# A change to a kernel

A Trainium2 kernel in raw Bass. Each change is traced through the code before it is run; then its result is given, and at the end why.

## The inputs

From the reference program:

~~~python
D_MODEL = 1024
BATCH = 1
SEQ = 256
DEPTH = 2
LRU_WIDTH = D_MODEL // 2
LRU_HEADS = 8
LRU_HEAD_DIM = LRU_WIDTH // LRU_HEADS
CONV_WIDTH = 4
LRU_C = 8.0
RWKV_WIDTH = D_MODEL // 2
RWKV_HEAD_DIM = 64
RWKV_HEADS = RWKV_WIDTH // RWKV_HEAD_DIM
DECAY_LORA = 64
AAA_LORA = 64
GATE_LORA = 128
RWKV_IN = 3 * RWKV_WIDTH + DECAY_LORA + AAA_LORA + GATE_LORA
EVEN_IN = 2 * LRU_WIDTH + RWKV_IN
GN_EPS = 64e-5
DIFF_HEAD_DIM = 64
DIFF_HEADS = D_MODEL // (2 * DIFF_HEAD_DIM)
DIFF_V_DIM = 2 * DIFF_HEAD_DIM
QKV_DIM = 2 * DIFF_HEADS * 2 * DIFF_HEAD_DIM + DIFF_HEADS * DIFF_V_DIM
ROPE_DIM = DIFF_HEAD_DIM // 4
ROPE_THETA = 500000.0
Q_BLOCK = 128
FFN_DIM = 2816
N_EXPERTS = 8
TOP_K = 2
EXPERT_DIM = 3584
RMS_EPS = 1e-6
F32 = jnp.float32
GRID_W = 64
CTX_LEN = 256
QBLK = 128
ROPE_THETA_2 = 10000.0
EPS = 1e-6
POOL_GROUPS = 4
POOL_CH = 64
POOL_DIM = POOL_GROUPS * POOL_CH
POOL_WINDOWS = (2, 4, 8, 16)
HEAD_DIM = 64
GQA_HEADS = 12
GQA_KV_HEADS = 4
MLA_HEADS = 8
MLA_V = 64
def setup_inputs(seed=0):
    out = dict(first_inputs(seed))
    for name, value in second_inputs(seed + 1).items():
        if name != "x":
            out[name + "_2"] = value
    return out
def setup_inputs(seed=0):
    import zlib
    import numpy as np
    out = dict(_drawn_inputs(seed))
    spreads = {}
    factors = {'e_gate_a_b': 8.0,
     'e_gate_x_b': 8.0,
     'e_k_k': 4.963,
     'e_k_a': 2.825,
     'e_gn_w': 3.714,
     'e_gn_b': 3.824,
     'o_k_norm': 3.162,
     'o_lambda_q1': 2.693,
     'o_subln': 3.998,
     'ctx_2': 3.295,
     'l0_ada_b_2': 4.057,
     'l0_norm_mix_2': 5.975,
     'l0_norm_ffn_2': 2.684,
     'l0_pool_scale_2': 5.824,
     'l0_q_gain_2': 8.0,
     'l0_k_gain_2': 8.0,
     'l1_ada_b_2': 4.533,
     'l1_norm_mix_2': 8.0,
     'l1_norm_ffn_2': 2.964,
     'l1_mla_q_a_gain_2': 8.0,
     'l1_mla_kv_a_gain_2': 8.0,
     'l1_mla_w_uq_2': 4.619,
     'l1_mla_q_gain_2': 8.0,
     'l1_mla_k_gain_2': 8.0,
     'l1_na_q_gain_2': 8.0,
     'l1_na_k_gain_2': 8.0,
     'l1_na_rpb_2': 40.765}
    for name, (base, spread) in spreads.items():
        noise = np.random.default_rng([zlib.crc32(name.encode()), seed]).standard_normal(out[name].shape)
        drawn = base * np.exp(spread * noise) if base else spread * noise
        out[name] = jnp.asarray(drawn.astype(out[name].dtype))
    for name, factor in factors.items():
        out[name] = (out[name] * factor).astype(out[name].dtype)
    return out
~~~

## The kernel

This version passes the check below. Parts that the changes do not touch are left out, as marked.

~~~python
import math
import numpy as np
import concourse.bass as bass
from concourse import mybir
from contextlib import ExitStack
P = 128
D = 1024
KD = D // P
T = 256
NT = T // P
F_FFN = 2816
N_EXP = 8
F_EXP = 3584
RING = 4
SLOT = 3 * D
FBLK = 128
NB_FFN = F_FFN // FBLK
# ... lines 18 to 26 left out
COLS = 384
# ... lines 28 to 37 left out
FIRST = {}
# ... lines 39 to 77 left out
def program(nc, x_in, ctx_in, pos_in, pack_in, const_in, band_in, bias_in, stream_in, out):
# ... lines 79 to 85 left out
    MUL, ADD, SUB, MAX, MIN = ALU.mult, ALU.add, ALU.subtract, ALU.max, ALU.min
    ctx = ExitStack()
    with ctx:
        def sb(name, cols, dt=f32):
            return ctx.enter_context(nc.sbuf_tensor(name, [P, cols], dt))
# ... lines 91 to 97 left out
        small = sb("small", 768)
        ARENA = (nc.sbuf_usable_end - 16512) // 4 - (RING * SLOT + 2 * NT * D + N_PACK + N_CONST + 192 + 64 + 768) - 40
        with nc.sbuf_tensor("arena", [P, ARENA], f32) as arena:
            pass
        PARTS0 = 10240
        LOW = 6144
        r_low = sb("r_low", LOW, f32r)
        r_mid = sb("r_mid", PARTS0 - LOW, f32r)
        r_high = sb("r_high", 29696 - PARTS0, f32r)
        psum = ctx.enter_context(nc.psum_tensor("psum", [P, 8, 512], f32))
        sems = {}
        def sem(name):
            if name not in sems:
                sems[name] = ctx.enter_context(nc.semaphore(name))
            return sems[name]
# ... lines 113 to 120 left out
        def parts(o, n, spec, **kw):
            base, tile = (0, r_low) if o < LOW else (LOW, r_mid) if o < PARTS0 else (PARTS0, r_high)
            v = tile[:, o - base:o - base + n]
            return v.rearrange(spec, **kw)
        def vec(name, i=0, n=1):
            o = PACK[name][0] + i
            return pack[:, o:o + n]
# ... lines 128 to 135 left out
        x_tm = x[:, :].rearrange("p (j d) -> p j d", j=NT)
# ... lines 137 to 162 left out
        ss, ctx_rstd = sm("ss", 4), sm("ctx_rstd", 2)
        scT = sm("scT", 16)
# ... lines 165 to 175 left out
        def squares_act(act):
            act.activation(eps_root, eps_col, ACT.Sqrt)
            for j in range(NT):
# ... lines 179 to 181 left out
                act.activation(xn[:, j, :], x_tm[:, j, :], ACT.Square, accum_out=ss[:, j:j + 1]).then_inc(sem("x_squares"), 1)
# ... lines 183 to 229 left out
        def rows_lo_dve(dve, src, gain, hi, lo, hi_name, hi0, lo_name, filler, rstd_ctx=None):
            rstd = tokens_root_dve(dve, NT if rstd_ctx is None else 2 * NT)
            dve.tensor_scalar(rows_tm[:, 0, :], src[:, 0, :], rstd[:, 0:1], None, MUL)
            step(dve, dve.tensor_scalar(rows_tm[:, 1, :], src[:, 1, :], rstd[:, 1:2], None, MUL), "norm_xn")
            if rstd_ctx is not None:
                step(dve, dve.tensor_copy(rstd_ctx, rstd[:, NT:2 * NT]), "dve_step")
            filler()
            for half in range(2):
                dve.wait_ge(sem(hi_name), hi0 + half + 1)
                for c in range(4 * half, 4 * half + 4):
                    ins = dve.scalar_tensor_tensor(lo[:, c, :], chunk_ps(c), gain(c), hi[:, c, :].bitcast(f32), MUL, SUB)
                if half or lo_name == "px_lo":
                    ins.then_inc(sem(lo_name), 1)
            dve.sem_inc(sem("norm_half"), 1)
            dve.sem_inc(sem("norm_hT"), 1)
# ... lines 245 to 249 left out
        def idle_pe(pe, n, bank=7):
# ... lines 251 to 260 left out
        O_SPLIT = 11264
        w_hi, w_lo = [parts(O_SPLIT + i * 4 * D, 4 * D, "p (b n) -> p b n", b=2) for i in range(2)]
        d_hi, d_lo = [parts(O_SPLIT + (8 + 4 * i) * D, 4 * D, "p (b n) -> p b n", b=4)
                      for i in range(2)]
        x_hi, x_lo = [parts(o, 2048, "p (k t) -> p k t", k=KD) for o in (0, 27648)]
        def blocks(name, n, bank, o, ready, used, hi, lo):
            def pair(at):
# ... lines 268 to 274 stand in the diff
            return (nb - 4) // RING, 2 + (nb - 4) // RING * RING
        def gate_up_pe(pe, f, at, i):
# ... lines 277 to 293 stand in the diff
            pe.wait_ge(sem(s + "_h"), blk + 1)
            pe.wait_ge(f["used"][r], turn + 1)
            for j in range(tiles):
                for hf in range(2):
                    dst = psum[:, f["bank"] - 2 * tiles + 2 * j + hf, :]
                    hi, lo = [d[:, i % 4, hf * 512:(hf + 1) * 512] for d in (d_hi, d_lo)]
                    h_hi, h_lo = f["h_hi"][:, b, j * P:(j + 1) * P], f["h_lo"][:, b, j * P:(j + 1) * P]
                    pe.matmul(dst, h_hi, hi, start=first, stop=False)
                    pe.matmul(dst, h_hi, lo, start=False, stop=False)
                    ins = pe.matmul(dst, h_lo, hi, start=False, stop=last)
# ... lines 304 to 306 left out
        def blocks_pe(pe, f, ph, t0, b0, nb, spread):
            def gu(i, it=0):
                gate_up_pe(pe, f, place(ph, t0, b0, i, it), i)
            def dn(i, it=0):
                down_pe(pe, f, place(ph, t0, b0, i, it), i, i == 0, i == nb - 1, i == nb - 1)
            loops, tail = turns(nb)
            gu(0)
            gu(1)
            dn(0)
            with pe.Fori(0, loops) as it:
                for u in range(RING):
                    gu(2 + u, it)
                    dn(1 + u, it)
            for i in range(tail, nb):
                gu(i)
                dn(i - 1)
                if spread and i == tail + 1:
                    spread()
            dn(nb - 1)
        def split_act(act, f, at, i):
            r, turn, blk = at
            act.wait_ge(f["ready"][r], turn * 16 + 16)
            for part in range(2):
                act.activation(w_hi[:, i % 2, part * D:part * D + D], slot_of[r][:, part * D:part * D + D], ACT.Copy)\
                   .then_inc(sem(f["name"] + "_w_hi"), 1)
            if i >= 4 or f.get("ahead"):
                act.wait_ge(sem(f["name"] + "_dn"), blk - 3 + f.get("ahead", 0))
            act.activation(d_hi[:, i % 4, :], slot_of[r][:, 2 * D:3 * D], ACT.Copy).then_inc(sem(f["name"] + "_w_hi"), 1)
# ... lines 335 to 344 stand in the diff
            def stage(i, it=0):
                silu_act(act, f, at(i, it), i)
# ... lines 347 to 356 left out
        def split_dve(dve, f, at, i, first=0, end=3):
            r, turn, blk = at
            for part in range(first, end):
                o = part * D
                hi, lo = [w[:, i % 2, o:o + D] if part < 2 else d[:, i % 4, :] for w, d in ((w_hi, d_hi), (w_lo, d_lo))]
                dve.wait_ge(sem(f["name"] + "_w_hi"), blk * 3 + (part + 1))
                ins = dve.tensor_tensor(lo, slot_of[r][:, o:o + D], hi.bitcast(f32), SUB)
                if part == 1:
                    ins.then_inc(sem(f["name"] + "_w_lo"), 1)
                elif part == 2:
                    ins.then_inc(f["used"][r], 1)
# ... lines 368 to 379 stand in the diff
                return place(ph, t0, b0, i, it)
            def stage(i, it=0):
# ... lines 382 to 390 left out
            for i in range(tail, nb):
                stage(i)
# ... lines 393 to 404 stand in the diff
            if gain:
                rows_hi_act(act, k, gain, x_hi, "x_hi")
            else:
                act.wait_ge(sem("norm_tr"), 4 * k + 4)
                ffn_x_hi_act(act, swiglu, 0, k + 1)
            split_act(act, swiglu, ffn_at(name, q, 1), 1)
            blocks_act(act, swiglu, n0 % RING, n0 // RING, q * NB_FFN, NB_FFN)
        def first_split_dve(dve, name, q):
            split_dve(dve, swiglu, ffn_at(name, q, 0), 0, 0, 2)
        def ffn_norm_dve(dve, k, q, name, src, gain, shift):
            norm_dve(dve, k, src, gain, shift, 0, lambda: first_split_dve(dve, name, q), rooted=True)
        def ffn_x_hi_act(act, f, cond, ready=None):
            for half in range(2):
# ... lines 418 to 420 left out
                act.activation(f["x_hi"][:, ks, :], hT[:, ks, T * cond:T * cond + T], ACT.Copy).then_inc(sem("x_hi"), 1)
        def ffn_x_lo_dve(dve, f, q, cond):
            for half in range(2):
                ks = slice(4 * half, 4 * half + 4)
                dve.wait_ge(sem("x_hi"), 2 * q + half + 1)
                ins = dve.tensor_tensor(f["x_lo"][:, ks, :], hT[:, ks, T * cond:T * cond + T],
                                        f["x_hi"][:, ks, :].bitcast(f32), SUB)
            ins.then_inc(sem("x_lo"), 1)
        def ffn_dve(dve, q, name, spread=None, meanwhile=None):
            n0 = FIRST[name]
            split_dve(dve, swiglu, ffn_at(name, q, 0), 0, 2, 3)
            split_dve(dve, swiglu, ffn_at(name, q, 1), 1)
            if meanwhile:
                meanwhile()
            blocks_dve(dve, swiglu, n0 % RING, n0 // RING, q * NB_FFN, NB_FFN, spread)
        def add_tokens(dve, q, dst, scale_row=None, tmp=None, name="rms_in"):
            for j in range(NT):
                for hf in range(2):
                    if 2 * j + hf < 2 * NT - 1:
                        out_tile_dve(dve)
                    else:
                        dve.wait_ge(sem("ffn_dn"), (q + 1) * NB_FFN)
                    add_half_dve(dve, dst, j, hf, 0, scale_row, tmp, name if hf or name != "rms_in" else "dve_step")
        def out_tile_pe(pe, n0, lhs, j, first, last):
# ... lines 445 to 458 left out
        def out_proj_pe(pe, n0, lhs, tiles):
            for t, j in enumerate(tiles):
                out_tile_pe(pe, n0, lambda k: lhs[:, k, :], j, t == 0, t + 1 == len(tiles))
# ... lines 462 to 475 left out
        def add_tile_dve(dve, dst, j, src, scale_row=None, tmp=None):
# ... lines 477 to 480 left out
        def out_x_dve(dve, n0, scale_row=None, tmp=None, bank=0, halves=True):
            for j in range(NT):
                for hf in range(2):
                    if hf == 0 and (halves or j + 1 < NT):
                        out_tile_dve(dve)
                    elif j + 1 == NT:
                        slot_used(dve, n0 + 2)
                    add_half_dve(dve, x_tm, j, hf, bank, scale_row, tmp, "rms_in" if hf else "dve_step")
        ADA_0 = [0, 1, 4, 6, 10, 11, ADA_SLOTS - ADA_LATE, ADA_SLOTS]
        ADA_SPLIT = ADA_0[3]
        COND_AT = 32 - 2
        cond_z = [ar(o, KD * 62, "p (k n) -> p k n", k=KD) for o in (29200, 25600)]
# ... lines 493 to 499 stand in the diff
            step(dve, dve.tensor_copy(z[:, :, COND_AT:COND_AT + 2], scT.rearrange("p (k n) -> p k n", k=KD)), "ada_z")
        def ada_slot(l, s):
# ... lines 502 to 530 left out
        def ada_mods_dve(dve, l):
            dve.wait_ge(sem("ada_tr"), l + 1)
            b = vec(f"l{l}_ada_b_2", 0, 48).unsqueeze(2).to_broadcast([P, 48, 2])
# ... lines 534 to 538 left out
            for which in range(2):
                g = vec(f"l{l}_norm_{('mix', 'ffn')[which]}_2", 0, 8)
# ... lines 541 to 655 left out
        def lru_dve(dve):
# ... lines 657 to 659 left out
            for c in range(4):
                S(dve.tensor_scalar(u1[:, c, :], pj[:, c, 1:257], vec("e_conv_w", c), vec("e_conv_b", c), MUL, ADD))
            for n in range(1, 4):
                for c in range(4):
                    S(dve.scalar_tensor_tensor(u1[:, c, :], pj[:, c, 1 + n:257 + n], vec("e_conv_w", 4 * n + c),
# ... lines 665 to 686 left out
        def lru_pe(pe):
            pe.wait_ge(sem("lru_dve"), 2)
            for q, name in enumerate(("gate_a", "gate_x")):
# ... lines 690 to 698 stand in the diff
                                         bias=vec(b, c))
            ins.then_inc(sem("lru_act"), 1)
            act.wait_ge(sem("lru_dve"), 3)
            act.activation(u4, u2, ACT.Exp)
# ... lines 703 to 707 left out
        def shift_dve(dve, c0, c1, name):
            for c in range(c0, c1):
                step(dve, dve.scalar_tensor_tensor(ps[:, c, :], pj[:, 8 + c, 3:259], vec("e_shift_mu", c), ps[:, c, :],
# ... lines 711 to 718 left out
        def rwkv_in_dve(dve):
# ... lines 720 to 728 left out
            for c in range(4):
                S(dve.scalar_tensor_tensor(t5[:, c, :], k[:, c, :], vec("e_k_k", c),
# ... lines 731 to 736 left out
            S(dve.tensor_tensor(t2, t4, t2, SUB), "rw_dve")
            dve.wait_ge(sem("rw_act"), RW_A)
            S(dve.tensor_tensor(t1, t1, k, MUL))
            for c in range(4):
                S(dve.scalar_tensor_tensor(nrm[:, c, :], r[:, c, :], vec("e_r_k", c), t1[:, c, :], MUL, MUL),
# ... lines 742 to 754 left out
        def rwkv_keys_act(act):
            act.wait_ge(sem("rw_dve"), RW_K)
            for c in range(4):
                ins = act.activation(nrm[:, c, :], ps[:, 4 + c, :], ACT.Square, scale=vec("e_k_k", c))
# ... lines 759 to 762 left out
               .then_inc(sem("rw_act"), 1)
        def rwkv_in_act(act):
# ... lines 765 to 771 stand in the diff
                                         bias=vec(b, c))
                if q == 0:
# ... lines 774 to 780 stand in the diff
            act.activation(gg, psum[:, 4:6, :].rearrange("p b (c t) -> p (b c) t", c=2), ACT.Copy)\
               .then_inc(sem("rw_act"), 1)
            act.wait_ge(sem("rw_dve"), RW_CUM)
            act.activation(t2, t2, ACT.Exp)
            step(act, act.activation(t6, t4, ACT.Exp), "act_step")
            act.activation(t4, t4, ACT.Exp, scale=-1.0).then_inc(sem("rw_act"), 1)
# ... lines 787 to 795 left out
        def rwkv_in_pe(pe):
# ... lines 797 to 801 left out
            for c in range(4):
                at = (c % 2) * T
                pe.matmul(psum[:, c // 2, at:at + T], w2a2[0:64, c * P:(c + 1) * P], arena[0:64, 0:256],
# ... lines 805 to 817 stand in the diff
            head_sum_pe(pe)
            ada_pe(pe, 0, ADA_0[2], ADA_0[3])
# ... lines 820 to 1046 left out
        def rwkv_out_pe(pe):
# ... lines 1048 to 1052 left out
            n0 = FIRST["e_out"]
            def part(k, j):
# ... lines 1055 to 1099 left out
        def split_proj(tag, name, widths, tiles, n, hi, lo, x, piece0, done, turn=0, mm0=0):
# ... lines 1101 to 1107 left out
        def piece_act(act, f, i):
            src, hi, lo = piece(f, i)
# ... lines 1110 to 1117 left out
        def piece_dve(dve, f, i):
            src, hi, lo = piece(f, i)
            dve.wait_ge(sem("piece_hi"), f["piece0"] + i + 1)
            dve.tensor_tensor(lo, src, hi.bitcast(f32), SUB).then_inc(sem("piece_lo"), 1)
# ... lines 1122 to 1143 left out
        def split_proj_pe(pe, f):
            for s, w in enumerate(f["widths"]):
                if s >= 2:
                    pe.wait_ge(sem(f["tag"] + "_ev"), s - 1)
                for half in range(2):
# ... lines 1149 to 1153 left out
                    for j in range(f["tiles"][s]):
                        dst = psum[:, 4 * ((s + f["turn"]) % 2) + j, 0:w]
                        for k in range(KD // 2):
                            hi, lo = f["hi"][:, b, k * w:(k + 1) * w], f["lo"][:, b, k * w:(k + 1) * w]
# ... lines 1158 to 1161 left out
                    ins.then_inc(w_used[(f["n0"] + s) % RING] if half else sem("piece_mm"), 1)
# ... lines 1163 to 1228 left out
        def diff_cols_act(act):
# ... lines 1230 to 1232 left out
            act.activation(lam2, lam2, ACT.Exp).then_inc(sem("df_sin"), 1)
        def diff_dve(dve):
# ... lines 1235 to 1239 left out
            for s in range(N_QKV):
                for i in next_pieces(qkv_split, s):
                    piece_dve(dve, qkv_split, i)
                if s in (2, 3, 5, 6):
                    part, j = s // 4, (s + 1) % 3 % 2
# ... lines 1245 to 1332 left out
        def diff_pe(pe):
            split_proj_pe(pe, qkv_split)
            for part in range(2):
                pe.wait_ge(sem("df_rope"), part + 1)
                pe.wait_ge(sem("qkv_ev"), N_QKV - 1 + part)
# ... lines 1338 to 1396 left out
        gts = sm("gts", 4)
# ... lines 1398 to 1410 left out
        before = ar(8960, P)
# ... lines 1412 to 1463 left out
        def moe_gate_up_pe(pe, at):
            r, turn, pair = at
            for k in range(KD):
                if k == 0:
                    pe.wait_ge(sem("moe_w_lo"), 3 * pair + 2)
                elif k == 4:
                    pe.wait_ge(sem("moe_w_lo"), 3 * pair + 3)
                hi, lo = [steps_of(w[:, 0, :], k) for w in (wp_hi, wp_lo)]
# ... lines 1472 to 1477 left out
        def moe_transpose_pe(pe, at, p, chunks=(), ctx_parts=()):
# ... lines 1479 to 1493 left out
        def moe_down_pe(pe, at, p):
            r, turn, pair = at
            pe.wait_ge(sem("moe_h"), pair + 1)
            pe.wait_ge(e_used[r + 1], turn + 1)
            for h in range(2):
                for hf in range(2):
                    dst = psum[:, 4 + hf, :]
                    hi, lo = [d[:, 2 * (p % 2) + h, hf * 512:(hf + 1) * 512] for d in (d_hi, d_lo)]
# ... lines 1502 to 1573 left out
        def moe_split_act(act, at, p, first=0, end=6, free=True):
            r, turn, pair = at
            for q in range(first, end):
# ... lines 1577 to 1581 left out
                if q < 4:
                    if free:
                        act.wait_ge(sem("moe_gu"), 4 * pair + (q - 3))
                    dst = steps_of(wp_hi[:, 0, :], 2 * q, 2)
                else:
                    act.wait_ge(sem("moe_dn"), 2 * pair + (q - 7 + AHEAD))
                    dst = d_hi[:, 2 * (p % 2) + q - 4, :]
                act.activation(dst, src, ACT.Copy).then_inc(sem("moe_w_hi"), 1)
        def moe_stage_act(act, at, nxt, p, chunks=(), ctx_parts=(), out=None, xe_next=False):
# ... lines 1591 to 1593 left out
            act.activation(e_silu.rearrange("p (b n) -> p b n", b=2), gate_up[:, :, 0, :], ACT.Silu).then_inc(sem("moe_silu"), 1)
# ... lines 1595 to 1602 left out
            for src, k in zip(spare, chunks):
                act.activation(xe[:, k, :], src, ACT.Copy, scale=vec("o_ln_ffn", k))
# ... lines 1605 to 1616 left out
        def moe_act(act):
            for c in range(KD):
# ... lines 1619 to 1622 left out
                ins = act.activation(hT[:, c, 0:T], chunk_ps(c), ACT.Copy, scale=vec("o_ln_ffn", c))
            ins.then_inc(sem("norm_act"), 1)
            for j in range(NT):
                act.activation(rows_hi(j), xn[:, j, :].rearrange("p (k e) -> p k e", k=KD), ACT.Copy)\
# ... lines 1627 to 1633 stand in the diff
            moe_split_act(act, moe_at(0, 0), 0, 3, 6, False)
            moe_stage_act(act, moe_at(0, 0), moe_at(0, 1), 0)
            def visit(v, more):
# ... lines 1637 to 1649 left out
        def visit_col(v, j):
            return bass.ds(v * NT + j, 1) if not isinstance(v, int) else slice(v * NT + j, v * NT + j + 1)
# ... lines 1652 to 1658 left out
        def moe_xe_dve(dve, v):
            dve.wait_ge(sem("moe_gather"), 2 * v + 1)
            gain = vec("o_ln_ffn", 0, 4).unsqueeze(2).to_broadcast([P, 4, CAP])
# ... lines 1662 to 1666 left out
            dve.tensor_tensor(xe_lo, xe, xe_hi.bitcast(f32), SUB).then_inc(sem("moe_xe"), 1)
        def moe_split_dve(dve, at, p, first=0, end=6):
            r, turn, pair = at
            for q in range(first, end):
                src = piece_of(r, q)
                hi, lo = [steps_of(w[:, 0, :], 2 * q, 2) if q < 4 else d[:, 2 * (p % 2) + q - 4, :]
                          for w, d in ((wp_hi, d_hi), (wp_lo, d_lo))]
                dve.wait_ge(sem("moe_w_hi"), 6 * pair + (q + 1))
                ins = dve.tensor_tensor(lo, src, hi.bitcast(f32), SUB)
# ... lines 1676 to 1679 left out
        def moe_stage_dve(dve, at, nxt, p, out=None, xe_next=None):
# ... lines 1681 to 1685 left out
            if xe_next is not None:
                dve.wait_ge(sem("moe_xe_hi"), xe_next + 2)
                dve.tensor_tensor(xe_lo, xe, xe_hi.bitcast(f32), SUB).then_inc(sem("moe_xe"), 1)
# ... lines 1689 to 1707 left out
        def moe_rows_lo_dve(dve, j):
            dve.wait_ge(sem("moe_rows_hi"), j + 1)
            hi = rows_hi(j).bitcast(f32)
            step(dve, dve.tensor_tensor(xn_lo[:, j, :].rearrange("p (k e) -> p k e", k=KD),
                                        xn[:, j, :].rearrange("p (k e) -> p k e", k=KD), hi, SUB), "dve_step")
        def moe_plan_dve(dve):
# ... lines 1714 to 1732 left out
            for j in range(NT):
                S(dve.tensor_tensor(gts[:, 2 + j:3 + j], top[:, 8 * j + 1:8 * j + 2], top[:, 8 * j:8 * j + 1], SUB),
# ... lines 1735 to 1747 left out
            moe_split_dve(dve, moe_at(0, 0), 0, 2, 3)
        def moe_weights_dve(dve):
# ... lines 1750 to 1756 stand in the diff
            for j in range(NT):
                S(dve.tensor_scalar(oneh, iota8, topf[:, 2 * j + 1:2 * j + 2], gts[:, j:j + 1], ALU.is_equal, MUL))
                S(dve.tensor_scalar(wgt[:, :, j], iota8, topf[:, 2 * j:2 * j + 1], gts[:, 2 + j:3 + j],
# ... lines 1760 to 1764 left out
        def moe_more_visits_dve(dve):
# ... lines 1766 to 1769 left out
            S(dve.tensor_tensor(rank, rank, over, SUB))
# ... lines 1771 to 1833 left out
        def spread_out_dve(dve, q, dst, bank=6):
            dve.wait_ge(sem("spread_ps"), q + 1)
            step(dve, dve.tensor_copy(dst, psum[:, bank:bank + 2, :].rearrange("p b n -> p (b n)")), "spread_ev")
        def spread_dve(dve, q, layer, idx, cond, dst, diag, bank=6):
            spread_diag_dve(dve, layer, idx, cond, diag)
            spread_out_dve(dve, q, dst, bank)
        def spread_pe(pe, q, diag, bank=6):
            pe.wait_ge(sem("spread_diag"), q + 1)
            for b in range(2):
                ins = pe.matmul(psum[:, bank + b, :], cst("ones"), diag[:, 512 * b:512 * b + 512], start=True, stop=True)
            ins.then_inc(sem("spread_ps"), 1)
# ... lines 1845 to 1974 left out
        def l0_piece_act(act, i):
            src, hi, lo = l0_piece(i)
# ... lines 1977 to 1981 left out
        def l0_piece_dve(dve, i):
            src, hi, lo = l0_piece(i)
            dve.wait_ge(sem("piece_hi"), L0_PIECE0 + i + 1)
            dve.tensor_tensor(lo, src, hi.bitcast(f32), SUB).then_inc(sem("piece_lo"), 1)
        def l0_lo_dve(dve, cond, ks, turn):
            dve.wait_ge(sem("l0_x_hi"), turn)
            hi, lo = l0_x[cond]
# ... lines 1989 to 2010 left out
        def l0_unit_pe(pe, u):
# ... lines 2012 to 2016 left out
            for half in range(2):
                i = 2 * q + half
                pe.wait_ge(sem("piece_lo"), L0_PIECE0 + i + 1)
                for j in range(NT):
                    dst = psum[:, l0_bank(q, cond) + j, 0:COLS]
                    tk = slice(j * P, (j + 1) * P)
                    for k in range(KD // 2):
                        kk = half * (KD // 2) + k
                        hi, lo = [t[:, i % 4, k * COLS:(k + 1) * COLS] for t in (l0_hi, l0_lo)]
# ... lines 2026 to 2153 left out
        def l0_dve(dve):
# ... lines 2155 to 2173 left out
            for m in range(2):
                for c in range(2):
                    S(dve.tensor_scalar(mixT[c][:, m * T:m * T + T], psum[:, 3 + m, c * T:c * T + T],
                                        vec("l0_pool_scale_2", c), None, MUL), "pool_yev" if m * c else "dve_step")
# ... lines 2178 to 2183 left out
            def add_x(j):
                add_tile_dve(dve, x_tm, j, psum[:, 2 * j:2 * j + 2, :].rearrange("p b n -> p (b n)"), gB[0], gtmp)
            def ahead():
                split_dve(dve, swiglu, ffn_at("l0_ffn", 1, 0), 0)
# ... lines 2188 to 2192 left out
            norm_dve(dve, 5, xc_tm, lambda c: ge(0, 1, 1, c), lambda c: mod[0][:, 24 + c, 1:2], T, ahead, True, bank=4)
            ffn_x_lo_dve(dve, pair[0], 1, 1)
            split_dve(dve, swiglu, ffn_at("l0_ffn", 1, 1), 1)
# ... lines 2196 to 2199 left out
        def axial_dve(dve, v, groups, width, name, j, half, scratch):
# ... lines 2201 to 2203 left out
            cos, sin = [tab[:, f, :, :].unsqueeze(1).to_broadcast([P, groups, 2, half]) for f in range(2)]
            tmp = [scratch[:, 2 * i * n:2 * (i + 1) * n].rearrange("p (g a d) -> p g a d", g=groups, a=2) for i in range(2)]
# ... lines 2206 to 2216 stand in the diff
                else:
                    spread_diag_dve(dve, layer, 5, cond, fdiag)
# ... lines 2219 to 2225 stand in the diff
        ctx_fm = ar(27648, 2048, "p (k t) -> p k t", k=KD)
        def pair_at(i):
            n0 = FIRST["l0_ffn"]
            return place(n0 % RING, n0 // RING, NB_FFN, i, 0)
# ... lines 2230 to 2236 left out
        def pair_pe(pe):
            pe.wait_ge(sem("x_lo"), 2)
            for i in range(N_PAIR):
                half = i // NB_FFN
                if i == NB_FFN:
                    pe.wait_ge(sem("x_lo"), 3)
                gate_up_pe(pe, pair[half], pair_at(i), i)
# ... lines 2244 to 2252 left out
                if i == NB_FFN + 1:
                    pe.wait_ge(sem("pair_sum"), 1)
                if i:
                    b = (i - 1) % NB_FFN
                    down_pe(pe, pair[0], pair_at(i - 1), i - 1, b == 0, b == NB_FFN - 1)
                if i in (2, NB_FFN + 2):
                    if half:
                        pe.wait_ge(sem("pair_ev"), KD)
                    spread_pe(pe, 2 + half, fdiag)
            down_pe(pe, pair[1], pair_at(N_PAIR - 1), N_PAIR - 1, False, True)
        def pair_act(act):
            split_act(act, swiglu, pair_at(0), 0)
# ... lines 2265 to 2269 left out
            for i in range(N_PAIR):
# ... lines 2271 to 2286 left out
                if i == CTX_TURN + KD:
                    act.wait_ge(sem("pair_ev"), 2 * KD)
                    act.activation(x_hi, ctx_fm, ACT.Copy).then_inc(sem("px_hi"), 1)
# ... lines 2290 to 2303 left out
        def pair_dve(dve):
            for i in range(N_PAIR):
                half = i // NB_FFN
                hidden_dve(dve, swiglu, pair_at(i), i)
                if i == NB_FFN:
                    dve.wait_ge(sem("ffn_dn"), 2 * NB_FFN)
# ... lines 2310 to 2321 left out
                if i == CTX_TURN + KD:
                    dve.wait_ge(sem("px_hi"), 3)
                    dve.tensor_tensor(x_lo, ctx_fm, x_hi.bitcast(f32), SUB).then_inc(sem("px_lo"), 1)
# ... lines 2325 to 2333 left out
        l1_hi, l1_lo = [[parts(o, 2 * HALF, "p (b n) -> p b n", b=2) for o in at] for at in ((14976, 21120), (18048, 24192))]
        l1_x = ((low[:, :, T:2 * T], low[:, :, 0:T]), (x_hi, x_lo))
# ... lines 2336 to 2371 left out
        def l1_piece_act(act, i):
            src, hi, lo = l1_piece(i)
# ... lines 2374 to 2380 stand in the diff
            elif i == 10:
                act.wait_ge(sem("piece_mm"), N_QKV + 1)
# ... lines 2383 to 2385 left out
        def l1_piece_dve(dve, i):
            src, hi, lo = l1_piece(i)
            dve.wait_ge(sem("piece_hi"), L1_PIECE0 + i + 1)
            dve.tensor_tensor(lo, src, hi.bitcast(f32), SUB).then_inc(sem("piece_lo"), 1)
        def l1_unit_pe(pe, u):
# ... lines 2391 to 2393 left out
            for half in range(2):
                i = i0 + half
                pe.wait_ge(sem("piece_lo"), L1_PIECE0 + i + 1)
                src, hi, lo = l1_piece(i)
                for j in range(NT):
                    dst = psum[:, bank + j, 0:w]
                    tk = slice(j * P, (j + 1) * P)
                    for k in range(KD // 2):
# ... lines 2402 to 2404 left out
                        pe.matmul(dst, xh[:, kk, tk], lo[:, kw], start=False, stop=False)
# ... lines 2406 to 2610 left out
        def l1_dve(dve):
# ... lines 2612 to 2627 left out
            dve.wait_ge(sem("ffn_dn"), 3 * NB_FFN)
# ... lines 2629 to 2684 left out
        def _(sp):
# ... lines 2686 to 2727 left out
            with sp.Fori(N_EXP - 1, n_visits) as v:
                expert = sp.value_load(plan_i[0:1, bass.ds(v + 1, 1)], min_val=0, max_val=N_EXP - 1)
# ... lines 2730 to 2738 left out
            n0 = FIRST["l1_in"]
            g0 = n0 // RING + 1
# ... lines 2741 to 2744 left out
            for n in [*range(g0 * RING, n0 + 4), n0 + 6, n0 + 7, n0 + 4, n0 + 5, *range(n0 + 8, (g0 + 2) * RING)]:
# ... lines 2746 to 2756 left out
        def _(pe):
# ... lines 2758 to 2767 left out
            rwkv_out_pe(pe)
            ada_pe(pe, 0, ADA_0[6], ADA_0[7])
# ... lines 2770 to 2776 stand in the diff
            diff_pe(pe)
            idle_pe(pe, 3, 5)
# ... lines 2779 to 2788 left out
        def _(act):
# ... lines 2790 to 2792 left out
            act.activation(lexp, lz, ACT.Exp, scale=-1.0).then_inc(sem("lru_act"), 1)
# ... lines 2794 to 2805 left out
            ffn_act(act, 1, 0, "e_ffn", lambda c: vec("e_ln_ffn", c))
# ... lines 2807 to 2817 left out
            ffn_act(act, 7, 3, "l1_ffn")
        @block.vector
# ... lines 2820 to 2826 stand in the diff
            lru_dve(dve)
            ctx_squares_dve(dve)
            rwkv_keys_dve(dve)
            rwkv_in_dve(dve)
            rwkv_dve(dve)
            rwkv_out_dve(dve)
# ... lines 2833 to 2839 stand in the diff
                        lambda: first_pieces_dve(dve, qkv_split, 0, 1))
            dve.wait_ge(sem("ctx_in"), 32)
            diff_dve(dve)
            norm_dve(dve, 3, x_tm, lambda c: vec("o_ln_ffn", c), None, 0, None, rooted=True, shared=True)
            moe_dve(dve)
            norm_dve(dve, 4, x_tm, lambda c: ge(0, 0, 0, c), lambda c: mod[0][:, c, 0:1], 0,
# ... lines 2846 to 2849 left out
            gated_ffn_dve(dve, 5, 7, 3, 1, 0, x_tm, "l1_ffn")
def constants():
# ... lines 2852 to 2873 left out
    for g, w in enumerate((2, 4, 8, 16)):
        lo, hi = np.clip(tok - w // 2, 0, T), np.clip(tok - w // 2 + w, 0, T)
        src = np.arange(T)[:, None]
        band[g] = ((src >= lo) & (src < hi)) / (hi - lo).astype(np.float32) - (src == tok)
# ... lines 2878 to 2905 left out
def stream(i):
    w = np.zeros((N_STREAM, P, SLOT), np.float32)
    def columns(n0, m, widths, nk):
        at = 0
# ... lines 2910 to 2912 left out
    def rows(n0, m):
        for s in range(3):
            part = m[3 * s * P:min(3 * s + 3, KD) * P]
# ... lines 2916 to 2982 left out
~~~

## The check

Each version is built for the chip and then run in the instruction-level simulator with its race detector on. The run must end, and the outputs must be finite and agree with the reference within bounds. A version can fail by a data race, a semaphore race, a deadlock, NaN or inf, wrong values, a read of memory that it has not written, or a refusal by the build. The simulator fills memory that was never written with NaN and refuses most reads of bytes that still belong to an earlier tile. The race detector takes semaphore waits and drains, with what follows from them, as order. Queue order serves between TensorE's matmuls and transposes, except in the row-tile case below; on another engine it does not order a compute instruction's write after an earlier compute instruction's read, whatever the distance. It also counts as data races, when nothing orders them, two engines on one PSUM bank and 32-partition quadrant, reads included; two matmuls from different row tiles of one tiling mode into one bank and quadrant; and two Pool instructions in which different Q7 cores both read or both write the same 16 partitions, the cores being counted from each operand's start partition. A wait on an engine's compute instruction covers its earlier compute instructions. Most reads of SBUF or PSUM bytes last written under another tensor's name are refused, padding included.

## Change 1, to the kernel above

~~~diff
--- before.py
+++ after.py
@@ -268,7 +268,7 @@
                 return ar(at, 2 * n, "p (b t) -> p b t", b=2)
             h_hi, h_lo = [parts(PARTS0 + 2 * n * i, 2 * n, "p (b t) -> p b t", b=2) for i in range(2)]
             return {"name": name, "n": n, "bank": bank, "ready": ready, "used": used, "x_hi": hi, "x_lo": lo,
-                    "silu": pair(o), "h": pair(o + 2 * n), "h_hi": h_hi, "h_lo": h_lo}
+                    "x_both": None, "silu": pair(o), "sums": pair(o + 2 * n), "h_hi": h_hi, "h_lo": h_lo}
         def place(ph, t0, b0, i, it):
             return (ph + i) % RING, it + (t0 + (ph + i) // RING), it * RING + (b0 + i)
         def turns(nb):
@@ -277,17 +277,20 @@
             r, turn, blk = at
             s, n, b = f["name"], f["n"], i % 2
             pe.wait_ge(sem(s + "_w_lo"), blk + 1)
-            if i >= 2:
-                pe.wait_ge(sem(s + "_h"), blk - 1)
+            if i >= 1:
+                pe.wait_ge(sem(s + "_sum"), 2 * blk)
             for part in range(2):
+                dst = psum[:, f["bank"] + part, 0:2 * n]
                 for k in range(KD):
                     o = part * D + k * P
-                    dst = psum[:, f["bank"] + b, part * n:part * n + n]
                     hi, lo = w_hi[:, b, o:o + P], w_lo[:, b, o:o + P]
-                    pe.matmul(dst, hi, f["x_hi"][:, k, :], start=(k == 0), stop=False)
-                    pe.matmul(dst, hi, f["x_lo"][:, k, :], start=False, stop=False)
-                    ins = pe.matmul(dst, lo, f["x_hi"][:, k, :], start=False, stop=(k == KD - 1))
-            ins.then_inc(sem(s + "_gu"), 1)
+                    if f["x_both"]:
+                        pe.matmul(dst, hi, f["x_both"](k), start=(k == 0), stop=False)
+                    else:
+                        pe.matmul(dst[:, 0:n], hi, f["x_hi"][:, k, :], start=(k == 0), stop=False)
+                        pe.matmul(dst[:, n:2 * n], hi, f["x_lo"][:, k, :], start=False, stop=False)
+                    ins = pe.matmul(dst[:, n:2 * n], lo, f["x_hi"][:, k, :], start=False, stop=(k == KD - 1))
+                ins.then_inc(sem(s + "_gu"), 1)
         def down_pe(pe, f, at, i, first, last, marks=False):
             r, turn, blk = at
             s, b, tiles = f["name"], i % 2, f["n"] // P
@@ -335,10 +338,14 @@
         def silu_act(act, f, at, i):
             r, turn, blk = at
             s, b = f["name"], i % 2
-            act.wait_ge(sem(s + "_gu"), blk + 1)
-            if i >= 2:
-                act.wait_ge(sem(s + "_h"), blk - 1)
-            act.activation(f["silu"][:, b, :], psum[:, f["bank"] + b, 0:f["n"]], ACT.Silu).then_inc(sem(s + "_silu"), 1)
+            if i >= 1:
+                act.wait_ge(sem(s + "_h"), blk)
+            for part in range(2):
+                act.wait_ge(sem(s + "_gu"), 2 * blk + (part + 1))
+                act.activation(f["sums"][:, part, :], psum[:, f["bank"] + part, 0:f["n"]], ACT.Copy)\
+                   .then_inc(sem(s + "_half"), 1)
+            act.wait_ge(sem(s + "_sum"), 2 * blk + 1)
+            act.activation(f["silu"][:, b, :], f["sums"][:, 0, :], ACT.Silu).then_inc(sem(s + "_silu"), 1)
         def blocks_act(act, f, ph, t0, b0, nb):
             def at(i, it=0):
                 return place(ph, t0, b0, i, it)
@@ -368,12 +375,17 @@
         def hidden_dve(dve, f, at, i):
             r, turn, blk = at
             s, n, b = f["name"], f["n"], i % 2
+            for part in range(2):
+                dve.wait_ge(sem(s + "_half"), 2 * blk + (part + 1))
+                dve.tensor_tensor(f["sums"][:, part, :], f["sums"][:, part, :], psum[:, f["bank"] + part, n:2 * n], ADD)\
+                   .then_inc(sem(s + "_sum"), 1)
+            up = f["sums"][:, 1, :]
             dve.wait_ge(sem(s + "_silu"), blk + 1)
-            up = psum[:, f["bank"] + b, n:2 * n]
-            dve.tensor_tensor(f["h"][:, b, :], f["silu"][:, b, :], up, MUL)
-            dve.tensor_tensor(f["h_hi"][:, b, :], f["silu"][:, b, :], up, MUL).then_inc(sem(s + "_h_hi"), 1)
+            dve.wait_ge(sem(s + "_sum"), 2 * blk + 2)
+            dve.tensor_tensor(f["h_hi"][:, b, :], f["silu"][:, b, :], up, MUL)
+            dve.tensor_tensor(up, f["silu"][:, b, :], up, MUL).then_inc(sem(s + "_h_hi"), 1)
             dve.wait_ge(sem(s + "_h_hi"), blk + 1)
-            dve.tensor_tensor(f["h_lo"][:, b, :], f["h"][:, b, :], f["h_hi"][:, b, :].bitcast(f32), SUB)\
+            dve.tensor_tensor(f["h_lo"][:, b, :], up, f["h_hi"][:, b, :].bitcast(f32), SUB)\
                .then_inc(sem(s + "_h"), 1)
         def blocks_dve(dve, f, ph, t0, b0, nb, spread):
             def at(i, it=0):
@@ -393,12 +405,19 @@
                 if spread and i - tail in (0, 1):
                     spread(i - tail)
         swiglu = blocks("ffn", T, 4, O_W, w_ready, w_used, x_hi, x_lo)
+        def x_rows(at, per_k):
+            def both(k):
+                return bass.AP(tensor=r_low, offset=T * k, ap=[[LOW, P], [at + (per_k - T) * k, 2], [1, T]])
+            return both
+        e_swiglu = dict(swiglu, x_lo=parts(4096, 2048, "p (k t) -> p k t", k=KD), x_both=x_rows(4096, T))
+        l1_swiglu = dict(swiglu, x_lo=parts(2048, 4096, "p (k t) -> p k t", k=KD)[:, :, T:2 * T],
+                         x_both=x_rows(2048 + T, 2 * T))
         def ffn_at(name, q, i):
             return place(FIRST[name] % RING, FIRST[name] // RING, q * NB_FFN, i, 0)
-        def ffn_pe(pe, q, name, spread=None):
+        def ffn_pe(pe, f, q, name, spread=None):
             n0 = FIRST[name]
             pe.wait_ge(sem("x_lo"), q + 1)
-            blocks_pe(pe, swiglu, n0 % RING, n0 // RING, q * NB_FFN, NB_FFN, spread)
+            blocks_pe(pe, f, n0 % RING, n0 // RING, q * NB_FFN, NB_FFN, spread)
         def ffn_act(act, k, q, name, gain=None):
             n0 = FIRST[name]
             split_act(act, swiglu, ffn_at(name, q, 0), 0)
@@ -493,7 +512,7 @@
         ada_rows = [mat("gate_a")[:, 0:COLS], ar(27648, COLS)]
         def ada_act(act):
             act.wait_ge(sem("head_in"), 32)
-            act.activation(scT, vec("cond", 0, 16), ACT.Silu).then_inc(sem("ada_silu"), 1)
+            act.activation(scT, vec("cond", 0, 16), ACT.Silu).then_inc(sem("small_act"), 1)
         def ada_z_dve(dve, l):
             z = cond_z[l]
             step(dve, dve.memset(z, 0.0), "dve_step")
@@ -690,9 +709,9 @@
                 for c in range(4):
                     ins = pe.matmul(psum[:, 4 + 2 * q + c // 2, (c % 2) * T:(c % 2) * T + T],
                                     mat(name)[:, c * P:(c + 1) * P], u1[:, c, :], start=True, stop=True)
-            ins.then_inc(sem("lru_gates"), 1)
+            ins.then_inc(sem("rw_gates"), 1)
         def lru_act(act):
-            act.wait_ge(sem("lru_gates"), 1)
+            act.wait_ge(sem("rw_gates"), 1)
             for q, (t, b) in enumerate(((u2, "e_gate_a_b"), (u3, "e_gate_x_b"))):
                 for c in range(4):
                     ins = act.activation(t[:, c, :], psum[:, 4 + 2 * q + c // 2, (c % 2) * T:(c % 2) * T + T], ACT.Sigmoid,
@@ -765,7 +784,7 @@
             act.wait_ge(sem("rw_dve"), RW_SHIFT)
             act.activation(arena[0:64, 0:256], ps[0:64, 12, :], ACT.Tanh)
             act.activation(ar(256, 256), ps[:, 13, :], ACT.Sigmoid).then_inc(sem("rw_act"), 1)
-            act.wait_ge(sem("rw_lora"), 1)
+            act.wait_ge(sem("rw_gates"), 2)
             for q, (t, b) in enumerate(((t2, "e_w0"), (t3, "e_a0"))):
                 for c in range(4):
                     ins = act.activation(t[:, c, :], psum[:, 2 * q + c // 2, (c % 2) * T:(c % 2) * T + T], ACT.Sigmoid,
@@ -774,7 +793,7 @@
                     ins.then_inc(sem("rw_act"), 1)
                 else:
                     step(act, ins, "act_step")
-            act.wait_ge(sem("rw_lora"), 2)
+            act.wait_ge(sem("rw_gates"), 3)
             for c in range(4):
                 ins = act.activation(t1[:, c, :], t3[:, c, :], ACT.Identity, bias=omka[:, c:c + 1], scale=vec("e_k_a", c))
             ins.then_inc(sem("rw_act"), 1)
@@ -805,13 +824,13 @@
                           start=True, stop=True)
                 ins = pe.matmul(psum[:, 2 + c // 2, at:at + T], w2a2[64:128, c * P:(c + 1) * P], ps[64:128, 12, :],
                                 start=True, stop=True)
-            ins.then_inc(sem("rw_lora"), 1)
+            ins.then_inc(sem("rw_gates"), 1)
             pe.wait_ge(sem("rw_dve"), RW_KK)
             for c in range(4):
                 at = (c % 2) * T
                 ins = pe.matmul(psum[:, 4 + c // 2, at:at + T], mat("g2")[:, c * P:(c + 1) * P], ar(256, 256),
                                 start=True, stop=True)
-            ins.then_inc(sem("rw_lora"), 1)
+            ins.then_inc(sem("rw_gates"), 1)
             ada_pe(pe, 0, ADA_0[1], ADA_0[2])
             pe.wait_ge(sem("rw_dve"), RW_BONUS)
             pe.wait_ge(sem("rw_act"), RW_GG)
@@ -1627,7 +1646,7 @@
                    .then_inc(sem("moe_rows_hi"), 1)
             moe_split_act(act, moe_at(0, 0), 0, 0, 3, False)
             act.wait_ge(sem("moe_top"), 1)
-            act.activation(gts[:, 0:2], gts[:, 2:4], ACT.Exp).then_inc(sem("moe_exp"), 1)
+            act.activation(gts[:, 0:2], gts[:, 2:4], ACT.Exp).then_inc(sem("small_act"), 1)
             act.activation(junk[:, 0:2], cst("freq")[:, 0:2], ACT.Silu)
             n_more = moe_more(act)
             moe_xe_act(act, 0)
@@ -1750,7 +1769,7 @@
             def S(ins, name="dve_step"):
                 step(dve, ins, name)
             iota8 = cst("iota")[:, 0:N_EXP]
-            dve.wait_ge(sem("moe_exp"), 1)
+            dve.wait_ge(sem("small_act"), 2)
             S(dve.tensor_scalar(gts[:, 2:4], gts[:, 0:2], 1.0, None, ADD))
             S(dve.reciprocal(gts[:, 2:4], gts[:, 2:4]))
             S(dve.tensor_tensor(gts[:, 0:2], gts[:, 0:2], gts[:, 2:4], MUL))
@@ -2206,11 +2225,11 @@
             rope_dve(dve, w[:, :, :, 0, :], w[:, :, :, 1, :], cos, sin, tmp, None)
         fB, fdiag, ftmp = ar(8192, 1024), ar(9216, 1024), ar(10240, 1024)
         def gated_ffn_pe(pe, g, q, name):
-            ffn_pe(pe, q, name, lambda: spread_pe(pe, g, fdiag))
+            ffn_pe(pe, l1_swiglu, q, name, lambda: spread_pe(pe, g, fdiag))
         def gated_ffn_dve(dve, g, k, q, layer, cond, dst, name):
             ffn_norm_dve(dve, k, q, name, dst, lambda c: ge(layer, 1, cond, c),
                          lambda c: mod[layer][:, 24 + c, cond:cond + 1])
-            ffn_x_lo_dve(dve, swiglu, q, 0)
+            ffn_x_lo_dve(dve, l1_swiglu, q, 0)
             def spread(turn):
                 if turn:
                     spread_out_dve(dve, g, fB)
@@ -2219,7 +2238,7 @@
             ffn_dve(dve, q, name, spread)
             add_tokens(dve, q, dst, fB, fdiag, "x_final")
         low = parts(2048, 4096, "p (k t) -> p k t", k=KD)
-        pair = (swiglu, dict(swiglu, x_hi=low[:, :, T:2 * T], x_lo=low[:, :, 0:T]))
+        pair = (swiglu, dict(swiglu, x_hi=low[:, :, T:2 * T], x_lo=low[:, :, 0:T], x_both=lambda k: low[:, k, :]))
         fp_tmp = ar(7168, 1024)
         N_PAIR = 2 * NB_FFN
         X_AT, CTX_TURN = 5, NB_FFN + 5
@@ -2374,7 +2393,7 @@
             if i % 2 == 0:
                 slot_ready(act, n_l1 + L1_ORDER[i // 2])
             if i < 2:
-                act.wait_ge(sem("ffn_gu"), 3 * NB_FFN)
+                act.wait_ge(sem("ffn_gu"), 6 * NB_FFN)
                 act.wait_ge(sem("ffn_dn"), 3 * NB_FFN - 2)
             elif i < 4:
                 act.wait_ge(sem("ffn_dn"), 3 * NB_FFN)
@@ -2770,7 +2789,7 @@
             norm_pe(pe, 1, rows_tm)
             ada_tr_pe(pe, 0)
             idle_pe(pe, 6)
-            ffn_pe(pe, 0, "e_ffn")
+            ffn_pe(pe, e_swiglu, 0, "e_ffn")
             idle_pe(pe, 4)
             norm_pe(pe, 2, rows_tm)
             idle_pe(pe, 4)
@@ -2820,7 +2839,7 @@
         def _(dve):
             dve.wait_ge(sem("x_in"), 16)
             norm_dve(dve, 0, x_tm, lambda c: vec("e_ln_mix", c), None, 0, lambda: dve.wait_ge(sem("head_in"), 32))
-            dve.wait_ge(sem("ada_silu"), 1)
+            dve.wait_ge(sem("small_act"), 1)
             ada_z_dve(dve, 0)
             cols_dve(dve)
             step(dve, dve.memset(pj[:, :, 0:4], 0.0), "dve_step")
@@ -2833,7 +2852,7 @@
             def ahead():
                 ada_rows_dve(dve)
                 first_split_dve(dve, "e_ffn", 0)
-            rows_lo_dve(dve, x_tm, lambda c: vec("e_ln_ffn", c), x_hi, x_lo, "x_hi", 0, "x_lo", ahead, ctx_rstd)
+            rows_lo_dve(dve, x_tm, lambda c: vec("e_ln_ffn", c), x_hi, e_swiglu["x_lo"], "x_hi", 0, "x_lo", ahead, ctx_rstd)
             ffn_dve(dve, 0, "e_ffn", None, lambda: ada_mods_dve(dve, 0))
             add_tokens(dve, 0, x_tm)
             rows_lo_dve(dve, x_tm, lambda c: vec("o_ln_mix", c), x_hi, x_lo, "px_hi", 0, "px_lo",
~~~

### Trace

**Step 1. Hunks.**
- `blocks`: adds `x_both`; `h` becomes `sums`, same bytes.
- `gate_up_pe`: gate goes to bank 4 and up to bank 5, each 512 wide; waits `ffn_sum`; `ffn_gu` rises twice per block.
- `silu_act`: copies columns 0:256 of each bank to `sums`, raising new `ffn_half`; Silu reads `sums`.
- `hidden_dve`: adds columns 256:512, raising new `ffn_sum`; the product is written in place into `sums[:,1]`.
- `x_rows`, `e_swiglu`, `l1_swiglu`: hand-built access pattern on `r_low`; `x_lo` moves.
- Renames: `ada_silu` and `moe_exp` to `small_act`; `lru_gates` and `rw_lora` to `rw_gates`.
- `gated_ffn_*`, `pair` and the main programs use the new dicts; `l1_piece_act` now waits `6 * NB_FFN`.

**Step 2. Accumulation bits.** With `x_both`, k=0 has `start=True` and writes all 512 columns. The `lo` matmul then adds into 256:512. One group per bank, 512 fp32, one bank.

Without `x_both` (`pair[0]`), the first matmul clears bank 4+part and writes 0:256. The second has `start=False` on 256:512. Does it add to stale data? The Trainium skill ("PSUM — Partial Sum Buffer") states that the first flag clears the bits of the whole bank, and that a flagless matmul overwrites where the bit is clear. So it overwrites, and the later ones add. The sum of halves is hi·hi + hi·lo + lo·hi, as before.

For `pair[1]`, `low[:, k, :]` is [lo | hi]. The left half holds w_hi·x_lo and the right holds w_hi·x_hi + w_lo·x_hi, giving the same total.

**Step 3. Hand-built pattern.** The offset is 256k, dim 0 steps `LOW`, one row of `r_low`.
- `x_rows(4096, T)`: step 4096, so the second run starts at 4096+256k, which is `e_swiglu["x_lo"][:, k, :]`. For k=7 it ends at 6144 = `LOW`.
- `x_rows(2304, 512)`: step 2304+256k, second run at 2304+512k. `l1_swiglu["x_lo"][:, k]` starts at 2048+512k+256, the same address. For k=7 it covers 5888..6144.

All later steps are below one row and below 32768.

**Step 4. Counters by hand.** Block blk raises `gu`, `half` and `sum` to 2blk+2, and `silu`, `h_hi` and `h` to blk+1.
- blk 0: the copies wait gu 1, 2; the adds wait half 1, 2; Silu waits sum 1; the products wait silu 1 and sum 2.
- blk 10: PE waits sum 20, both adds of block 9.
- blk 87 (q=3, last): gu reaches 176.

Each of these semaphores has one incrementing engine. `6 * NB_FFN` = 132 = 2×66 blocks (22 of `e_ffn`, 44 of the pair). The loop stages use i ≥ 1 on PE (`gu(2 + u, it)`). The ACT and DVE loop bodies are left out.

**Step 5. Banks 4 and 5.** Can two engines meet on a bank?
- ACT's copy of part p waits `gu` for that part, and PE is then in the other bank or outside banks 4 and 5.
- DVE's add waits `half`, so it follows ACT's read of that bank.
- PE's next block waits `sum >= 2 * blk`, covering both adds and, through `half`, both copies.
- Silu now reads SBUF only.

At i=0 there is no `sum` wait. For the pair and `l1_ffn`, PE's last `down_pe` before it waited `_h` ≥ blk, which follows the last adds; `e_ffn` has no earlier adds. In the pair, i=22 satisfies `i >= 1`.

**Step 6. SBUF hazards in `sums` and `silu`.**
- ACT overwrites `sums` after `wait_ge(_h, blk)`. That covers the previous `h_lo` subtraction and, through `silu`, the earlier Silu read.
- At i=0 of the pair and `l1_ffn` the order comes through `gu`, from PE's `_h` wait.
- Silu writes `silu[:, b]` after the same `_h` wait.
- DVE's add into `sums[:,1]` and Silu's read of `sums[:,0]` touch disjoint bytes.
- The `h_lo` subtraction waits `_h_hi`, raised by the in-place product, which covers the `h_hi` write.

**Step 7. The two products.**
`dve.tensor_tensor(f["h_hi"][:, b, :], f["silu"][:, b, :], up, MUL)` reads `up` = `sums[:, 1, :]`.
The next instruction, `dve.tensor_tensor(up, f["silu"][:, b, :], up, MUL)`, writes `up`.

Is that write ordered after the first read? The first product has no increment, and no wait or drain stands between the two. The waits `silu` ≥ 1 and `sum` ≥ 2 precede both instructions and cover only earlier work. The check states that off TensorE, queue order does not order a write after an earlier read. In the old code both products read PSUM and wrote separate buffers, so the pair is new. It is an unordered write-after-read on 256 fp32 per partition, first met at block 0 of `e_ffn`, on every schedule.

**Step 8. Deadlock before that point.** PE's `gu(1)` needs sum 2, which needs DVE in `hidden_dve(0)`. `ffn_dve` first issues the splits of blocks 0 and 1, and `ffn_act` issues `split_act` 0 and 1 before `blocks_act`. `w_lo` 2 is therefore reachable without `gu(1)`. In `silu_act(0)`, ACT waits gu, then sum 1, which DVE gives after half 1. The stage bodies, which place the split of block i+2, are left out. The old Silu preceded that split, and block 0's hidden step needs only gu 2 in the printed lines.

**Step 9. Merged semaphores.**
- `rw_gates`: all increments come from TensorE. `lru_pe` gives 1 and `rwkv_in_pe` gives 2 and 3, provided PE issues them in that order. That part of the PE program is left out; the DVE order is `lru_dve` then `rwkv_in_dve`.
- `small_act`: the first increment is met by DVE's wait for 1 at the start. The second follows `act.wait_ge(moe_top, 1)`, which is far later, so the wait for 1 cannot be met by it. The wait for 2 needs both.

**Step 10. Moved `x_lo`.** `rows_lo_dve` writes 4096..6144 through `parts`, under the name `r_low`, and raises `x_lo` for half 1. `ffn_pe` waits `x_lo` ≥ 1 before reading, so the read follows a write under that name. Whether `hT`, `rows_tm` or `O_W` are live at 4096..6144 is in lines left out. For `l1_ffn`, `ffn_x_lo_dve` writes the region that `l1_x` uses, which comes after block 0 of `e_ffn` in any case.

**Step 11. Legality.** Each add has one PSUM input and an fp32 SBUF output. The two-SBUF-input products start at partition 0. The semaphore count is unchanged: two added (`half`, `sum`), two merged away. The 3-dim moving operand holds 512 elements against a 512-column output; whether the builder wants matching shapes is not decided by printed lines.

**Step 12. Weighing.** Accumulation, addresses, bank exclusion and counters close. The write-after-read of step 7 is certain and lies at the first feed-forward block. A build refusal of the hand-built operand would come earlier but is only possible, and so is an overlap at 4096..6144. The forecast is a data race on `sums[:, 1, :]` between the two consecutive VectorE products.

Verdict before the run: it fails with a data race (chance of passing: 12 in 100).

### Result

The version passed the check. It also gave the right result on a Trainium2 chip.

## Why change 1 passed

A near version read memory that it had not written, or went out of bounds:

~~~text
RuntimeError: Attempt to read data for sbuf tensor r_all (id: 15) accessed memory that's potentially conflicting with
  - r_low (line 90, 
~~~

From that version to this one (the hunks that bear on the fault; one other is left out):

~~~diff
--- before.py
+++ after.py
@@ -102,7 +102,4 @@
         PARTS0 = 10240
         LOW = 6144
-        R_ALL = 29696
-        with nc.sbuf_tensor("r_all", [P, R_ALL], f32r) as r_all:
-            pass
         r_low = sb("r_low", LOW, f32r)
         r_mid = sb("r_mid", PARTS0 - LOW, f32r)
@@ -267,6 +264,4 @@
                       for i in range(2)]
         x_hi, x_lo = [parts(o, 2048, "p (k t) -> p k t", k=KD) for o in (0, 27648)]
-        def x_parts(k):
-            return bass.AP(tensor=r_all, offset=T * k, ap=[[R_ALL, P], [27648, 2], [1, T]])
         def blocks(name, n, bank, o, ready, used, hi, lo):
             def pair(at):
@@ -274,5 +269,5 @@
             h_hi, h_lo = [parts(PARTS0 + 2 * n * i, 2 * n, "p (b t) -> p b t", b=2) for i in range(2)]
             return {"name": name, "n": n, "bank": bank, "ready": ready, "used": used, "x_hi": hi, "x_lo": lo,
-                    "x_both": x_parts, "silu": pair(o), "sums": pair(o + 2 * n), "h_hi": h_hi, "h_lo": h_lo}
+                    "x_both": None, "silu": pair(o), "sums": pair(o + 2 * n), "h_hi": h_hi, "h_lo": h_lo}
         def place(ph, t0, b0, i, it):
             return (ph + i) % RING, it + (t0 + (ph + i) // RING), it * RING + (b0 + i)
@@ -286,9 +281,13 @@
                 pe.wait_ge(sem(s + "_sum"), 2 * blk)
             for part in range(2):
+                dst = psum[:, f["bank"] + part, 0:2 * n]
                 for k in range(KD):
                     o = part * D + k * P
-                    dst = psum[:, f["bank"] + part, 0:2 * n]
                     hi, lo = w_hi[:, b, o:o + P], w_lo[:, b, o:o + P]
-                    pe.matmul(dst, hi, f["x_both"](k), start=(k == 0), stop=False)
+                    if f["x_both"]:
+                        pe.matmul(dst, hi, f["x_both"](k), start=(k == 0), stop=False)
+                    else:
+                        pe.matmul(dst[:, 0:n], hi, f["x_hi"][:, k, :], start=(k == 0), stop=False)
+                        pe.matmul(dst[:, n:2 * n], hi, f["x_lo"][:, k, :], start=False, stop=False)
                     ins = pe.matmul(dst[:, n:2 * n], lo, f["x_hi"][:, k, :], start=False, stop=(k == KD - 1))
                 ins.then_inc(sem(s + "_gu"), 1)
@@ -407,10 +406,17 @@
                     spread(i - tail)
         swiglu = blocks("ffn", T, 4, O_W, w_ready, w_used, x_hi, x_lo)
+        def x_rows(at, per_k):
+            def both(k):
+                return bass.AP(tensor=r_low, offset=T * k, ap=[[LOW, P], [at + (per_k - T) * k, 2], [1, T]])
+            return both
+        e_swiglu = dict(swiglu, x_lo=parts(4096, 2048, "p (k t) -> p k t", k=KD), x_both=x_rows(4096, T))
+        l1_swiglu = dict(swiglu, x_lo=parts(2048, 4096, "p (k t) -> p k t", k=KD)[:, :, T:2 * T],
+                         x_both=x_rows(2048 + T, 2 * T))
         def ffn_at(name, q, i):
             return place(FIRST[name] % RING, FIRST[name] // RING, q * NB_FFN, i, 0)
-        def ffn_pe(pe, q, name, spread=None):
+        def ffn_pe(pe, f, q, name, spread=None):
             n0 = FIRST[name]
             pe.wait_ge(sem("x_lo"), q + 1)
-            blocks_pe(pe, swiglu, n0 % RING, n0 // RING, q * NB_FFN, NB_FFN, spread)
+            blocks_pe(pe, f, n0 % RING, n0 // RING, q * NB_FFN, NB_FFN, spread)
         def ffn_act(act, k, q, name, gain=None):
             n0 = FIRST[name]
@@ -2220,9 +2226,9 @@
         fB, fdiag, ftmp = ar(8192, 1024), ar(9216, 1024), ar(10240, 1024)
         def gated_ffn_pe(pe, g, q, name):
-            ffn_pe(pe, q, name, lambda: spread_pe(pe, g, fdiag))
+            ffn_pe(pe, l1_swiglu, q, name, lambda: spread_pe(pe, g, fdiag))
         def gated_ffn_dve(dve, g, k, q, layer, cond, dst, name):
             ffn_norm_dve(dve, k, q, name, dst, lambda c: ge(layer, 1, cond, c),
                          lambda c: mod[layer][:, 24 + c, cond:cond + 1])
-            ffn_x_lo_dve(dve, swiglu, q, 0)
+            ffn_x_lo_dve(dve, l1_swiglu, q, 0)
             def spread(turn):
                 if turn:
@@ -2847,5 +2853,5 @@
                 ada_rows_dve(dve)
                 first_split_dve(dve, "e_ffn", 0)
-            rows_lo_dve(dve, x_tm, lambda c: vec("e_ln_ffn", c), x_hi, x_lo, "x_hi", 0, "x_lo", ahead, ctx_rstd)
+            rows_lo_dve(dve, x_tm, lambda c: vec("e_ln_ffn", c), x_hi, e_swiglu["x_lo"], "x_hi", 0, "x_lo", ahead, ctx_rstd)
             ffn_dve(dve, 0, "e_ffn", None, lambda: ada_mods_dve(dve, 0))
             add_tokens(dve, 0, x_tm)
~~~

The riskiest new access is the 512-wide moving operand `f["x_both"](k)`, which reads `x_hi` and `x_lo` in one pattern. The deciding rule comes from the check's text: most reads of bytes last written under another tensor's name are refused.

The near version built the pattern on an alias, `bass.AP(tensor=r_all, ...)` with step 27648. `parts` writes `x_hi` (offset 0) under `r_low` and `x_lo` (offset 27648) under `r_high`. The message names the first pair: `r_all` conflicting with `r_low`.

This version reads through `tensor=r_low` and moves `x_lo` below `LOW` = 6144. `rows_lo_dve` writes `e_swiglu["x_lo"]` at 4096+256k, and `ffn_x_lo_dve(dve, l1_swiglu, q, 0)` writes at 2304+512k. Both end at 6144 for k=7. Plain `swiglu`, whose `x_lo` stays in `r_high`, has `"x_both": None` and issues two 256-column matmuls in place of the wide one. At k=0 the second overwrites, because `start=(k == 0)` clears the written-bits of the whole bank, as the Trainium skill ("PSUM — Partial Sum Buffer") states.

The two products on `up` raised no race. The check's text on a write after an earlier read and this result disagree there, and no message says why. The second product is in place and reads the bytes it writes; no run shown tests whether that is the reason. The chip run gave the right result; no chip run of the near version is shown.

The trace in hindsight. The forecast drawn from step 7 went wrong: "It is an unordered write-after-read on 256 fp32 per partition, first met at block 0 of `e_ffn`, on every schedule." Step 12 then called it "certain".

The step applied the check's sentence on writes after reads without asking whether this writer is an ordinary one. In `dve.tensor_tensor(up, f["silu"][:, b, :], up, MUL)`, `up` is both input and output, with the same pattern that the previous product reads, on the same queue. Each element is written only after this instruction's own read of it. That shape was printed and should have lowered "certain" to "possible". It would not have proved a pass. The passing version contains the pair unchanged.

The counts in steps 3, 4 and 11 recount correctly. Step 10 checked the tensor name for `x_lo`, but no step did so for the `x_hi` run, where the near version failed.

To carry over. When a hand-built access pattern joins two buffers into one operand, check that every run was last written under the tensor that the pattern names and ends within its row. When two consecutive VectorE instructions read the same bytes and the second writes them in place, rank the race as possible rather than certain: this one pair passed the detector and a chip run.
